# A change to a kernel

A Trainium2 kernel in Tile for eight cores. Each change is traced through the code before it is run; then its result is given, and at the end why.

## The inputs

From the reference program:

~~~python
D_MODEL = 1024
BATCH = 1
SEQ = 512
DEPTH = 1
CHUNK = 64
HEAD_DIM = 64
SWA_Q_HEADS = 8
SWA_KV_HEADS = 2
SWA_WINDOW = 128
WINDOW_CHUNKS = SWA_WINDOW // CHUNK
SWA_BLOCK = 128
FOX_HEADS = 4
SB_HEADS = 4
ATTN_BLOCK = 128
MIX_HEADS = SWA_Q_HEADS + FOX_HEADS + SB_HEADS
MIX_WIDTH = MIX_HEADS * HEAD_DIM
A_Q = SWA_Q_HEADS * HEAD_DIM
A_KV = SWA_KV_HEADS * HEAD_DIM
B_W = FOX_HEADS * HEAD_DIM
C_W = SB_HEADS * HEAD_DIM
IN_SPLITS = (A_Q, A_KV, A_KV, B_W, B_W, B_W, FOX_HEADS, C_W, C_W, C_W)
IN_WIDTH = A_Q + 2 * A_KV + 3 * B_W + FOX_HEADS + 3 * C_W
N_EXPERTS = 32
TOP_K = 4
D_EXPERT = D_MODEL
SWIGLU_LIMIT = 7.0
SWIGLU_ALPHA = 1.702
EXPERT_BLOCK = 256
EPS = 1e-5
kernel_name = "hybrid_chunk_causal_swa_fox_stickbreak_moe"
_drawn_inputs = setup_float32
def setup_float32(seed: int = 0) -> dict:
    key = jax.random.key(0)
    ks = jax.random.split(key, 20)
    nrm = lambda k, shape, s: jax.random.normal(k, shape, jnp.float32) * s
    d = D_MODEL
    return {
        "x": nrm(ks[0], (BATCH, SEQ, d), 1.0),
        "c": nrm(ks[1], (BATCH, d), 1.0),
        "norm1_gain": 1.0 + nrm(ks[2], (DEPTH, d), 0.05),
        "norm2_gain": 1.0 + nrm(ks[3], (DEPTH, d), 0.05),
        "ada_w": nrm(ks[4], (DEPTH, d, 6 * d), 0.5 * d ** -0.5),
        "ada_b": nrm(ks[5], (DEPTH, 6 * d), 0.02),
        "w_in": nrm(ks[6], (DEPTH, d, IN_WIDTH), d ** -0.5),
        "attn_sinks": nrm(ks[7], (DEPTH, SWA_Q_HEADS), 1.0),
        "forget_bias": 1.0 + nrm(ks[8], (DEPTH, FOX_HEADS), 0.5),
        "mix_out_gain": 1.0 + nrm(ks[9], (DEPTH, MIX_WIDTH), 0.05),
        "w_out": nrm(ks[10], (DEPTH, MIX_WIDTH, d), MIX_WIDTH ** -0.5),
        "router_w": nrm(ks[11], (DEPTH, d, N_EXPERTS), d ** -0.5),
        "router_b": nrm(ks[12], (DEPTH, N_EXPERTS), 0.01),
        "expert_w_gate_up": nrm(ks[13], (DEPTH, N_EXPERTS, d, 2 * D_EXPERT), d ** -0.5),
        "expert_b_gate_up": nrm(ks[14], (DEPTH, N_EXPERTS, 2 * D_EXPERT), 0.02),
        "expert_w_down": nrm(ks[15], (DEPTH, N_EXPERTS, D_EXPERT, d), D_EXPERT ** -0.5),
        "expert_b_down": nrm(ks[16], (DEPTH, N_EXPERTS, d), 0.02),
        "final_gain": 1.0 + nrm(ks[17], (d,), 0.05),
    }
def setup_float32(seed=0):
    import zlib
    import numpy as np
    out = dict(_drawn_inputs(seed))
    spreads = {}
    factors = {'attn_sinks': 64.0,
     'mix_out_gain': 2.738,
     'router_b': 12.698,
     'expert_b_gate_up': 8.0,
     'expert_b_down': 21.518}
    for name, (base, spread) in spreads.items():
        noise = np.random.default_rng([zlib.crc32(name.encode()), seed]).standard_normal(out[name].shape)
        drawn = base * np.exp(spread * noise) if base else spread * noise
        out[name] = __import__('jax').numpy.asarray(drawn.astype(out[name].dtype))
    for name, factor in factors.items():
        out[name] = (out[name] * factor).astype(out[name].dtype)
    return out
def setup_inputs():
    return {k: jnp.asarray(v).astype(jnp.bfloat16) for k, v in setup_float32(0).items()}
~~~

## The kernel

This version passes the check below. Parts that the changes do not touch are left out, as marked.

~~~python
import concourse.bass as bass
import concourse.tile as tile
from concourse import mybir
BF = mybir.dt.bfloat16
F32 = mybir.dt.float32
I32 = mybir.dt.int32
ALU = mybir.AluOpType
ACT = mybir.ActivationFunctionType
AXX = mybir.AxisListType.X
AXES = ("core_a", "core_b", "hbm")
GROUPS = [list(range(8))]
EPS = 1e-5
NEG = -1.0e30
C0 = 96
C1 = 128
NE = 32
HW = 1056
def input_shard_spec():
    return {
        "ada_w": (None, None, AXES),
        "ada_b": (None, AXES),
    }
def kernel(tc, ins, outs):
    nc = tc.nc
    out = outs[0]
    V, S, P, T = nc.vector, nc.scalar, nc.gpsimd, nc.tensor
    ds = bass.ds
    def bc(ap, shape):
        return ap.broadcast_to(shape)
    def mid(ap, n):
        return ap.unsqueeze(1).broadcast_to([ap.shape[0], n, ap.shape[1]])
    def last(ap, n):
        return ap.unsqueeze(2).broadcast_to([ap.shape[0], ap.shape[1], n])
    from contextlib import ExitStack
    with ExitStack() as es:
        con = es.enter_context(tc.sbuf_pool(name="con", bufs=1))
        wt = es.enter_context(tc.sbuf_pool(name="wt", bufs=7))
# ... lines 38 to 43 left out
        def ps(shape, dt=F32, tag="ps"):
            cnt[0] += 1
            return pools["p"].tile(shape, dt, name=f"ps{cnt[0]}", tag=tag)
        def ct(shape, dt, name):
            return con.tile(shape, dt, name=name)
        ET = mybir.EngineType
        ALL = {ET.PE, ET.DVE, ET.Activation, ET.Pool, ET.SP}
        NOSYNC = mybir.DependencyInfo(mybir.DependencyClass.NoSync, mybir.DependencyReason.DATA)
        SYNC = mybir.DependencyInfo(mybir.DependencyClass.Sync, mybir.DependencyReason.DATA)
# ... lines 53 to 55 left out
        def bulk(out_, in_, depth=None):
            i = nc.sync.dma_start(out=out_, in_=in_)
            depth = depth or flight[0]
            if len(hist) >= depth:
                tc.add_manual_dep(i.ins, hist[-depth], SYNC, reason="few loads in flight")
            if gate[0] is not None:
                tc.add_manual_dep(i.ins, gate[0], SYNC, reason="behind the exchange")
                gate[0] = None
            hist.append(i.ins.name)
        S.preload_act_table_set("natural_log_exp_and_others")
        att = ExitStack()
        at = att.enter_context(tc.sbuf_pool(name="at", bufs=1))
        aw = att.enter_context(tc.sbuf_pool(name="aw", bufs=2))
        pools["p"] = att.enter_context(tc.psum_pool(name="ppa", bufs=1))
        LO, HI = slice(0, 64), slice(64, 128)
        def a_(shape, dt, name, tag=None):
            return at.tile(shape, dt, name=name, tag=tag or name)
        def rsqrt(dst, src, scale):
            S.activation(out=dst, in_=src, func=ACT.Ln, scale=scale, bias=epst[0:src.shape[0], :])
            S.activation(out=dst, in_=dst, func=ACT.Exp, scale=-0.5)
        man = tc.manual_schedule(engines=ALL)
# ... lines 77 to 92 left out
        ada = wt.tile([128, 8, 768], BF, name="ada", tag="u")
# ... lines 94 to 96 left out
        win = wt.tile([128, 8, 580], BF, name="win", tag="u")
        wv = ins["w_in"][0].rearrange("(k p) n -> p k n", p=128)
        def win_load(dst, src):
            bulk(win[:, :, dst:dst + 64], wv[:, :, ds(src, 64)])
        nc.sync.dma_start(out=win[:, :, 448:452], in_=wv[:, :, 1536:1540], allow_slow_non_contiguous=True)
# ... lines 102 to 115 left out
        idb = ct([128, 128], BF, "idb")
        V.tensor_copy(idb[:], idf[:])
        io = ct([128, 128], F32, "io")
        P.iota(io[:], pattern=[[1, 128]], base=0, channel_multiplier=0, allow_small_or_imprecise_dtypes=True)
        k512 = aw.tile([128, 2, 512], F32, name="k512", tag="k512", bufs=1)
        P.iota(k512[:], pattern=[[-256, 2], [1, 512]], base=0, channel_multiplier=0, allow_small_or_imprecise_dtypes=True)
        di = aw.tile([128, 128], F32, name="di", tag="f2")
# ... lines 123 to 141 left out
        KB = a_([128, 576], BF, "KB")
# ... lines 143 to 148 left out
        S.activation(out=ce_[:], in_=ccol[:], func=ACT.Exp, scale=-1.0)
        V.tensor_scalar(out=ce_[:], in0=ce_[:], scalar1=1.0, scalar2=None, op0=ALU.add)
        V.reciprocal(ce_[:], ce_[:])
        ca = ct([128, 8], BF, "ca")
        V.tensor_mul(out=ca[:], in0=ce_[:], in1=ccol[:])
# ... lines 154 to 164 left out
        def mod_half(q):
            for j in range(6):
                for k in range(4):
                    T.matmul(pm[q][:, j:j + 1], lhsT=ada[:, 4 * q + k, 128 * j:128 * j + 128], rhs=ca[:, 4 * q + k:4 * q + k + 1], start=(k == 0), stop=(k == 3))
        def xn_T(b):
            for k in range(8):
                T.transpose(xnT[k // 2][:, k % 2, 128 * b:128 * b + 128], xn[:, b, 128 * k:128 * k + 128], idb[:])
# ... lines 172 to 179 left out
        V.tensor_add(out=mods[:], in0=pm[1][:, 0:6], in1=mods[:])
# ... lines 181 to 183 left out
        V.tensor_add(out=modr[:], in0=pmt[:], in1=adab[:])
        modall = ct([48, 128], F32, "modall")
        with tc.collective(replica_groups=GROUPS, shared_outs=[modall[:]], sems=1) as cc:
            inc = cc.remote_dma_broadcast_einops(modall[:], modr[:], remote_sem=cc.sems[0], repeat="R j p -> S (R j) p")
            cc.wait_inc(cc.sems[0], inc, acquire=[modall[:]])
        xs = a_([128, 8, 512], BF, "xs", "xh")
        for q in range(4):
# ... lines 191 to 198 left out
        V.tensor_scalar(out=half32[:], in0=io[:, ds(half, 1)], scalar1=32.0, scalar2=None, op0=ALU.mult)
        slope = ct([128, 1], F32, "slope")
        V.tensor_copy(slope[:], slt[:, ds(pid, 1)])
        S.activation(out=di[:], in_=di[:], func=ACT.Abs)
        wbias = a_([128, 4, 128], BF, "wbias")
        V.tensor_scalar(out=wbias[:], in0=mid(di[:], 4), scalar1=slope[:], scalar2=None, op0=ALU.mult)
        V.memset(wbias[0:64, 0, 64:128], NEG)
        V.tensor_add(out=qi[:], in0=qi[:], in1=half32[:])
        fmask = a_([128, 2, 512], BF, "fmask")
        V.tensor_scalar(out=fmask[:], in0=k512[:], scalar1=qi[:], scalar2=NEG, op0=ALU.is_gt, op1=ALU.mult)
        smi = aw.tile([128, 4, 8, 32], F32, name="smi", tag="k512", bufs=1)
# ... lines 210 to 219 left out
        V.scalar_tensor_tensor(out=a1[:], in0=mc[:, 8:16], scalar=1.0, in1=ncol[:, 0:8], op0=ALU.add, op1=ALU.mult)
# ... lines 221 to 228 left out
        V.scalar_tensor_tensor(out=a2[:], in0=mc[:, 32:40], scalar=1.0, in1=ncol[:, 8:16], op0=ALU.add, op1=ALU.mult)
        smask = a_([128, 4, 256], BF, "smask")
        V.tensor_scalar(out=smask[:], in0=smi[:].rearrange("p b s i -> p b (s i)"), scalar1=half32[:], scalar2=NEG, op0=ALU.is_ge, op1=ALU.mult)
# ... lines 232 to 235 left out
        wout = wt.tile([128, 8, 1024], BF, name="wout", tag="u")
# ... lines 237 to 240 left out
        def load_gu(e, nm, q):
            gv = ins["expert_w_gate_up"][0, ds(e, 1), :, :].rearrange("o (k p) n -> p (o k) n", p=128)
            w = wt.tile([128, 4, 2048], BF, name=f"wg{nm}{q}", tag="u")
            for k in range(4):
                bulk(w[:, k, :], gv[:, 4 * q + k, :])
            return w
        def load_dn(e, nm, gate_at=None):
            wd = wt.tile([128, 8, 1024], BF, name=f"wd{nm}", tag="u")
            dv = ins["expert_w_down"][0, ds(e, 1), :, :].rearrange("o (k p) n -> p (o k) n", p=128)
            for k in range(0, 8, 2):
                if gate_at and gate_at[0] == k:
                    gate[0] = gate_at[1]
                bulk(wd[:, k:k + 2, :], dv[:, k:k + 2, :])
            return wd
        def load_expert(e, nm):
            return [load_gu(e, nm, q) for q in range(2)], load_dn(e, nm)
        mgr = ct([16, 64], BF, "mgr")
# ... lines 258 to 292 left out
        def proj(p_, c0):
            for k in range(8):
                T.matmul(p_[:], lhsT=win[:, k, c0:c0 + 128], rhs=hT[:, k, :], start=(k == 0), stop=(k == 7))
# ... lines 296 to 302 left out
        S.activation(out=fya[:], in_=fy[:], func=ACT.Abs)
        S.activation(out=fya[:], in_=fya[:], func=ACT.Exp, scale=-1.0)
        S.activation(out=fya[:], in_=fya[:], func=ACT.Ln, bias=1.0)
        lf = ct([128, 4], F32, "lf")
        V.scalar_tensor_tensor(out=lf[:], in0=fy[:], scalar=0.0, in1=fya[:], op0=ALU.min, op1=ALU.subtract)
        lfh = ct([128, 4, 2], BF, "lfh")
        V.tensor_copy(lfh[:, :, 0], lf[:])
        V.tensor_sub(out=lfh[:, :, 1], in0=lf[:], in1=lfh[:, :, 0])
# ... lines 311 to 316 left out
        QS = a_([64, 256], BF, "QS")
        V.tensor_scalar(out=QS[:].rearrange("p (s i) -> p s i", i=32), in0=pC[0:64, :].rearrange(hv, h=2, i=32)[:, :, ds(half, 1), :].rearrange("p s o i -> p s (o i)"), scalar1=0.125, scalar2=None, op0=ALU.mult)
        KS = a_([64, 512], BF, "KS")
# ... lines 320 to 323 left out
        for hb in (1, 0):
# ... lines 325 to 330 left out
            az = aw.tile([128, 2, n], F32, name=f"az{hb}", tag=f"az{hb}", bufs=1)
# ... lines 332 to 339 left out
        QF = a_([128, 256], BF, "QF")
        V.tensor_scalar(out=QF[64:128, :].rearrange("p (s i) -> p s i", i=32), in0=pA[64:128, :].rearrange(hv, h=2, i=32)[:, :, ds(half, 1), :].rearrange("p s o i -> p s (o i)"), scalar1=0.125, scalar2=None, op0=ALU.mult)
        QA = a_([64, 512], BF, "QA")
# ... lines 343 to 353 left out
        V.tensor_reduce(out=wm[:], in_=pw[:], axis=AXX, op=ALU.max)
        V.tensor_scalar(out=wm[:], in0=wm[:], scalar1=snk[:], scalar2=-1.0, op0=ALU.max, op1=ALU.mult)
        wpr = aw.tile([128, 4, 128], F32, name="wpr", tag="f2")
# ... lines 357 to 360 left out
        S.activation(out=wsn[:], in_=wm[:], func=ACT.Exp, bias=snk[:])
# ... lines 362 to 387 left out
        def head_norm(dst, po, r, n, nm, bank):
            osq = aw.tile([128, 512], BF, name=f"osq{nm}", tag="b1", bufs=8)
            S.activation(out=osq[r, 0:n], in_=po, func=ACT.Square)
            pn = ps([128, 512], F32, bank)
            T.matmul(pn[r, 0:n], lhsT=onesb[r, 0:64], rhs=osq[r, 0:n], start=True, stop=True)
            ors = aw.tile([128, 512], F32, name=f"ors{nm}", tag="f2")
            S.activation(out=ors[r, 0:n], in_=pn[r, 0:n], func=ACT.Ln, scale=1.0 / 64, bias=epst[r, :])
            S.activation(out=ors[r, 0:n], in_=ors[r, 0:n], func=ACT.Exp, scale=-0.5)
            return V.tensor_mul(out=dst, in0=po, in1=ors[r, 0:n])
        poS = ps([128, 256], F32, "B6")
        for b in range(4):
            T.matmul(poS[HI, q0[b // 2]:256], lhsT=vv[:, b, 128:192], rhs=aT[b // 2][:, b % 2, :], start=(b == 0), stop=(b == 3), skip_group_check=True)
        fn = []
        for i in range(2):
            n = 256 * (i + 1)
            fm = aw.tile([128, 1], F32, name=f"fm{i}", tag="fm")
            V.tensor_reduce(out=fm[:], in_=pf[i][:, 0:n], axis=AXX, op=ALU.max, negate=True)
            fs = aw.tile([128, 1], F32, name=f"fs{i}", tag="fs")
            fp = aw.tile([128, 512], BF, name=f"fp{i}", tag="b1", bufs=8)
            S.activation(out=fp[:, 0:n], in_=pf[i][:, 0:n], func=ACT.Exp, bias=fm[:], accum_out=fs[:])
            V.reciprocal(fs[:], fs[:])
            f_ = aw.tile([128, 512], BF, name=f"fn{i}", tag="b1", bufs=8)
            V.tensor_scalar(out=f_[:, 0:n], in0=fp[:, 0:n], scalar1=fs[:], scalar2=None, op0=ALU.mult)
            fn.append(f_)
        V.tensor_add(out=wsum[:], in0=wsum[:], in1=wsn[:])
        V.reciprocal(wsum[:], wsum[:])
        wpn = aw.tile([128, 4, 128], BF, name="wpn", tag="b1", bufs=8)
        V.tensor_mul(out=wpn[:], in0=wpr[:], in1=last(wsum[:], 128))
        pwt = ps([128, 4, 128], BF, "B3")
        for j in range(4):
            T.transpose(pwt[:, j, :], wpn[:, j, :], idb[:])
        wpT = aw.tile([128, 4, 128], BF, name="wpT", tag="b1", bufs=8)
        V.tensor_copy(wpT[:], pwt[:])
# ... lines 421 to 425 left out
        for i in range(2):
            nb = 2 * (i + 1)
            pft = ps([128, 4, 128], BF, f"B{2 + 2 * i}")
            for b in range(nb):
                T.transpose(pft[:, b, :], fn[i][:, 128 * b:128 * b + 128], idb[:])
            ft = aw.tile([128, 4, 128], BF, name=f"ft{i}", tag="b1", bufs=8)
            V.tensor_copy(ft[:, 0:nb, :], pft[:, 0:nb, :])
# ... lines 433 to 441 left out
        rco = a_([128, 8, 64], BF, "rco")
        with tc.collective(replica_groups=GROUPS, shared_outs=[rco[:]], sems=1) as cc:
            inc = cc.remote_dma_broadcast_einops(rco[:], pay[:], remote_sem=cc.sems[0], rearrange="R p S f -> S p R f")
            cc.wait_inc(cc.sems[0], inc, acquire=[rco[:]])
        plc = ps([64, 32], F32, "B4")
        for k in range(8):
            T.matmul(plc[:], lhsT=mc[:, 24 + k:25 + k].broadcast_to([128, 64]), rhs=rwf[:, k, :], start=(k == 0), stop=(k == 7))
        lgc = a_([64, 32], F32, "lgc")
        V.tensor_add(out=lgc[:], in0=plc[:], in1=rbb[:])
        man = tc.manual_schedule(engines=ALL - {ET.SP})
        man.__enter__()
        hall = ct([128, 4, HW], BF, "hall")
        ccx = tc.collective(replica_groups=GROUPS, shared_outs=[hall[:]], sems=1)
        cc = ccx.__enter__()
        on = a_([128, 8, 64], BF, "on")
        V.tensor_mul(out=on[LO, :, :], in0=rco[LO, :, :], in1=last(mg[LO, 0:8], 64))
        for a in range(2):
            (V if a else P).tensor_mul(out=on[HI, 4 * a:4 * a + 4, :].rearrange("p t (h i) -> p (t h) i", h=2), in0=rco[HI, :, 32 * a:32 * a + 32], in1=last(mg[HI, 8 * a:8 * a + 8], 32))
        x2T = ct([128, 8, 64], F32, "x2T")
        x2a = a_([128, 8, 64], F32, "x2a")
# ... lines 462 to 467 left out
        for d in range(8):
            po = pop[d // 4][:, d % 4, :]
            for k in range(8):
                T.matmul(po, lhsT=wout[:, k, 128 * d:128 * d + 128], rhs=on[:, k, :], start=(k == 0), stop=(k == 7))
        for q in range(2):
            r = slice(4 * q, 4 * q + 4)
            V.tensor_mul(out=x2T[:, r, :], in0=pop[q][:], in1=last(mc[:, 16 + 4 * q:20 + 4 * q], 64))
            V.tensor_add(out=x2T[:, r, :], in0=x2T[:, r, :], in1=xT[:, r, :])
            S.activation(out=sq[:, r, :], in_=x2T[:, r, :], func=ACT.Square)
            V.tensor_mul(out=x2a[:, r, :], in0=x2T[:, r, :], in1=last(a2[:, r], 64))
            S.copy(x2b[:, r, :], x2a[:, r, :])
            for d in range(4 * q, 4 * q + 4):
                T.matmul(prs[:], lhsT=sq[:, d, :], rhs=onesb[:, 0:1], start=(d == 0), stop=(d == 7))
            for d in range(4 * q, 4 * q + 4):
                T.matmul(plg[:], lhsT=x2a[:, d, :], rhs=rwf[:, d, :], start=(d == 0), stop=(d == 7))
            for d in range(4):
                T.transpose(ph2[q][:, d, :], x2b[:, 4 * q + d, :], idb[:])
        rs2 = ct([64, 1], F32, "rs2")
        rsqrt(rs2[:], prs[:], 1.0 / 1024)
        lg = ct([64, 32], F32, "lg")
        V.scalar_tensor_tensor(out=lg[:], in0=plg[:], scalar=rs2[:], in1=lgc[:], op0=ALU.mult, op1=ALU.add)
        m8 = ct([64, 8], F32, "m8")
        V.max(out=m8[:], in_=lg[:])
        nm = ct([64, 1], F32, "nm")
        V.tensor_scalar(out=nm[:], in0=m8[:, 0:1], scalar1=-1.0, scalar2=None, op0=ALU.mult)
        ge = ct([64, 32], F32, "ge")
        last_exp = S.activation(out=ge[:], in_=lg[:], func=ACT.Exp, bias=nm[:])
        hp = a_([64, HW], BF, "hp")
        phf = [p_[:].rearrange("p a b -> p (a b)") for p_ in ph2]
        S.mul(hp[:, 512:1024], phf[1], rs2[:])
        V.tensor_scalar(out=hp[:, 0:512], in0=phf[0], scalar1=rs2[:], scalar2=None, op0=ALU.mult)
        gm = ct([64, 32], F32, "gm")
        gs = ct([64, 1], F32, "gs")
        V.scalar_tensor_tensor(out=gm[:], in0=lg[:], scalar=m8[:, 3:4], in1=ge[:], op0=ALU.is_ge, op1=ALU.mult, accum_out=gs[:])
        V.reciprocal(gs[:], gs[:])
        gf = ct([64, 32], BF, "gf")
        V.tensor_scalar(out=gf[:], in0=gm[:], scalar1=gs[:], scalar2=None, op0=ALU.mult)
        last_hp = V.tensor_copy(hp[:, 1024:1056], gf[:])
        inc = cc.remote_dma_broadcast_einops(hall[:], hp[:], remote_sem=cc.sems[0], repeat="R (b p) f -> S (R p) b f", sizes={"b": 4, "p": 16})
        cc.wait_inc(cc.sems[0], inc, acquire=[hall[:]])
        ccx.__exit__(None, None, None)
        pre_sig = S.preload_act_table_set("sigmoid_and_others")
        tc.add_manual_dep(pre_sig.ins, last_exp.ins.name, NOSYNC, reason="table order")
        man.__exit__(None, None, None)
        gate[0] = last_hp.ins.name
        wg1.append(load_gu(pid * 4 + 1, "1", 1))
        weights.append((wg1, load_dn(pid * 4 + 1, "1")))
        att.close()
        big = es.enter_context(tc.sbuf_pool(name="big", bufs=1, reuse_waits="tile"))
        wk = es.enter_context(tc.sbuf_pool(name="wk", bufs=2, reuse_waits="tile"))
        pools["p"] = es.enter_context(tc.psum_pool(name="ppm", bufs=8, reuse_waits="tile"))
        weights += [load_expert(pid * 4 + i, f"{i}") for i in (2, 3)]
        man = tc.manual_schedule(engines={ET.DVE, ET.PE, ET.Activation})
        man.__enter__()
        g2b = big.tile([128, 1024], F32, name="g2b")
        for dh in range(2):
            pg2 = ps([128, 512])
            for k in range(4):
                g = 40 + 4 * dh + k
                T.matmul(pg2[:, 128 * k:128 * k + 128], lhsT=idf[0:48, g:g + 1].broadcast_to([48, 128]), rhs=modall[:], start=True, stop=True)
            S.copy(g2b[:, 512 * dh:512 * dh + 512], pg2[:])
        def bias_cols(rows, nr, nm):
            pb = ps([128, 2, nr], BF)
            rv = rows[0:nr, :].rearrange("p (m two) -> p two m", two=2)
            for t in range(2):
                T.transpose(pb[:, t, :], rv[:, t, :], idb[0:nr, 0:nr])
            b = big.tile([128, 2, nr], F32, name=nm)
            V.tensor_copy(b[:, 0, :], pb[:, 0, :])
            V.tensor_scalar(out=b[:, 1, :], in0=pb[:, 1, :], scalar1=1.0, scalar2=None, op0=ALU.add)
            return b
        bcol = bias_cols(brow, 32, "bcol")
        pgt = ps([32, 64], BF)
        T.transpose(pgt[:], gf[:], idb[0:64, 0:64])
        gT = big.tile([32, 64], BF, name="gT")
        V.tensor_copy(gT[:], pgt[:])
        base = big.tile([128, 512], F32, name="base")
        pbd = ps([128, 512])
        for dh in range(2):
            T.matmul(pbd[64 * dh:64 * dh + 64, :], lhsT=gT[:], rhs=bdn[:, 512 * dh:512 * dh + 512], start=True, stop=True)
        for dh in range(2):
            r = slice(64 * dh, 64 * dh + 64)
            V.tensor_mul(out=base[r, :], in0=pbd[r, :], in1=g2b[r, 512 * dh:512 * dh + 512])
        px2 = ps([128, 512])
        for dh in range(2):
            for k in range(4):
                T.transpose(px2[64 * dh:64 * dh + 64, 128 * k:128 * k + 128], x2T[:, 4 * dh + k, :], idf[:])
        x2 = wk.tile([128, 512], F32, name="x2", tag="g_")
        S.copy(x2[:], px2[:])
        V.tensor_add(out=base[:], in0=base[:], in1=x2[:])
        pair = big.tile([128, 128], F32, name="pair")
# ... lines 558 to 561 left out
        for i in range(5):
            T.matmul(pwu2[:], lhsT=idb[:], rhs=wg0[0][:, 0, 0:512], start=True, stop=True)
        G = hall[:, :, 1024:1056]
        mk = big.tile([128, 4, 32], BF, name="mk")
        V.tensor_scalar(out=mk[:], in0=G, scalar1=0.0, scalar2=None, op0=ALU.is_gt)
        ppos = ps([128, 5, 32])
        for b in range(4):
            for b2 in range(b):
                T.matmul(ppos[:, b, :], lhsT=onesb[:], rhs=mk[:, b2, :], start=(b2 == 0), stop=False)
            T.matmul(ppos[:, b, :], lhsT=triU[:], rhs=mk[:, b, :], start=(b == 0), stop=True)
        for b2 in range(4):
            T.matmul(ppos[:, 4, :], lhsT=onesb[:], rhs=mk[:, b2, :], start=(b2 == 0), stop=(b2 == 3))
        t1 = big.tile([128, 4, 32], F32, name="t1")
        V.tensor_scalar(out=t1[:], in0=mk[:], scalar1=-1.0, scalar2=1.0e5, op0=ALU.add, op1=ALU.mult)
        pos = big.tile([128, 4, 32], F32, name="pos")
        V.tensor_add(out=pos[:], in0=ppos[:, 0:4, :], in1=t1[:])
        posl = big.tile([128, 4, 4], F32, name="posl")
        V.tensor_copy(posl[:], pos[:, :, ds(pid * 4, 4)])
        gl = big.tile([128, 4, 4], F32, name="gl")
        V.tensor_copy(gl[:], hall[:, :, ds(pid * 4 + 1024, 4)])
        def build_slots(n, pcol, nm):
            Ss = wk.tile([128, 4, n], BF, name=f"S{nm}", tag="Ss")
            for b in range(4):
                V.tensor_scalar(out=Ss[:, b, :], in0=io[:, 0:n], scalar1=pcol(b), scalar2=None, op0=ALU.is_equal)
            return Ss
        def gated(Sg, Ss, gcol):
            for b in range(4):
                P.tensor_scalar(out=Sg[:, b, :], in0=Ss[:, b, :], scalar1=gcol(b), scalar2=None, op0=ALU.mult)
        def back(Sg, nm):
            pt = ps([128, 4, 128], BF)
            for b in range(4):
                T.transpose(pt[:, b, :], Sg[:, b, :], idb[:])
            ST = big.tile([128, 512], BF, name=f"ST{nm}")
            S.copy(ST[:].rearrange("n (r b p) -> n b r p", r=8, b=4), pt[:].rearrange("n b (r p) -> n b r p", r=8))
            return ST
        def gather_mm(Ss, n, nm):
            Xg = wk.tile([128, 8, C1], BF, name=f"Xg{nm}", tag="Xg")
            pgs = []
            for k2 in range(2):
                pg = ps([128, 4, 128])
                pgs.append(pg)
                for kk in range(4):
                    k = 4 * k2 + kk
                    for b in range(4):
                        T.matmul(pg[:, kk, 0:n], lhsT=hall[:, b, 128 * k:128 * k + 128], rhs=Ss[:, b, :], start=(b == 0), stop=(b == 3))
            return Xg, pgs
        def gather_out(Xg, pgs, n):
            for k2 in range(2):
                V.tensor_add(out=Xg[:, 4 * k2:4 * k2 + 4, 0:n], in0=pgs[k2][:, :, 0:n], in1=last(mc[:, 24 + 4 * k2:28 + 4 * k2], n))
        sigs = [None]
        def hidden_mm(Xg, wg, q, n):
            wgv = [g[:].rearrange("p k (m two) -> p k two m", two=2) for g in wg]
            pgl = [ps([128, 4, 128]) for _ in range(2)]
            for t in range(2):
                for jj in range(4):
                    j = 4 * q + jj
                    for k in range(8):
                        T.matmul(pgl[t][:, jj, 0:n], lhsT=wgv[k // 4][:, k % 4, t, 128 * j:128 * j + 128], rhs=Xg[:, k, 0:n], start=(k == 0), stop=(k == 7))
            return pgl
        def hidden_out(act, pgl, bcol, bo, q, n, nm):
            gl_ = wk.tile([128, 4, C1], F32, name=f"g{nm}{q}", tag="g_")
            ll_ = wk.tile([128, 4, C1], F32, name=f"l{nm}{q}", tag="l_")
            for jj in range(4):
                j = bo + 4 * q + jj
                V.tensor_scalar(out=gl_[:, jj, 0:n], in0=pgl[0][:, jj, 0:n], scalar1=bcol[:, 0, j:j + 1], scalar2=7.0, op0=ALU.add, op1=ALU.min)
            sg = wk.tile([128, 4, C1], F32, name=f"s{nm}{q}", tag="s_", bufs=1)
            sigs[0] = S.activation(out=sg[:, :, 0:n], in_=gl_[:, :, 0:n], func=ACT.Sigmoid, scale=1.702)
            for jj in range(4):
                j = bo + 4 * q + jj
                V.tensor_scalar(out=ll_[:, jj, 0:n], in0=pgl[1][:, jj, 0:n], scalar1=bcol[:, 1, j:j + 1], scalar2=8.0, op0=ALU.add, op1=ALU.min)
            V.scalar_tensor_tensor(out=ll_[:, :, 0:n], in0=ll_[:, :, 0:n], scalar=-6.0, in1=gl_[:, :, 0:n], op0=ALU.max, op1=ALU.mult)
            V.tensor_mul(out=act[:, 4 * q:4 * q + 4, 0:n], in0=ll_[:, :, 0:n], in1=sg[:, :, 0:n])
        def new_act(nm):
            return wk.tile([128, 8, C1], BF, name=f"act{nm}", tag="act")
        def down(act, wd, n, nm):
            Y = big.tile([n, 1024], BF, name=f"Y{nm}")
            py = [ps([n, 512]) for _ in range(2)]
            for j in range(8):
                for dh in range(2):
                    T.matmul(py[dh][:], lhsT=act[:, j, 0:n], rhs=wd[:, j, 512 * dh:512 * dh + 512], start=(j == 0), stop=(j == 7))
            for dh in range(2):
                V.tensor_mul(out=Y[:, 512 * dh:512 * dh + 512], in0=py[dh][:], in1=g2b[0:n, 512 * dh:512 * dh + 512])
            return Y
        YT = big.tile([128, 8, 4 * C0], BF, name="YT")
        Sgs = big.tile([128, 4, 4 * C0], BF, name="Sgs")
        def down_mm(act, wd, py, js):
            for j in js:
                for m in range(8):
                    T.matmul(py[m // 4][:, m % 4, :], lhsT=wd[:, j, 128 * m:128 * m + 128], rhs=act[:, j, 0:C0], start=(j == 0 and m % 4 == 0), stop=(j == 7), skip_group_check=True)
        def down_out(py, i):
            for q in range(2):
                V.tensor_mul(out=YT[:, 4 * q:4 * q + 4, C0 * i:C0 * i + C0], in0=py[q][:], in1=last(mc[:, 40 + 4 * q:44 + 4 * q], C0))
        def chunk(u):
            r = slice(128 * u, 128 * u + 128)
            pY = ps([128, 8, 128], BF)
            for m in range(8):
                T.transpose(pY[:, m, :], YT[:, m, r], idb[:])
            Y = big.tile([128, 1024], BF, name=f"Yc{u}")
            S.copy(Y[:], pY[:].rearrange("p a b -> p (a b)"))
            return Y, back(Sgs[:, :, r], f"c{u}")
        def slots(i):
            Ss = build_slots(C0, lambda b: posl[:, b, i:i + 1], f"{i}")
            gated(Sgs[:, :, C0 * i:C0 * i + C0], Ss, lambda b: gl[:, b, i:i + 1])
            return Ss
        S_cur = slots(0)
        X_cur, pg_cur = gather_mm(S_cur, C0, "0")
        gather_out(X_cur, pg_cur, C0)
        S_cur = slots(1)
        nx = big.tile([128, 32], F32, name="nx")
        cn = big.tile([128, 32], F32, name="cn")
        V.tensor_copy(cn[:], ppos[:, 4, :])
        V.tensor_scalar(out=nx[:], in0=cn[:], scalar1=float(C0), scalar2=None, op0=ALU.is_gt)
        for i in range(1, 4):
            V.scalar_tensor_tensor(out=nx[:], in0=cn[:], scalar=float(C0 + i * C1), in1=nx[:], op0=ALU.is_gt, op1=ALU.add)
        cum = [big.tile([128, 32], F32, name=f"cum{i}") for i in range(2)]
        src = nx
        for i, st in enumerate((1, 2, 4, 8, 16)):
            dst = cum[i % 2]
            V.tensor_copy(dst[:, 0:st], src[:, 0:st])
            V.tensor_add(out=dst[:, st:32], in0=src[:, st:32], in1=src[:, 0:32 - st])
            src = dst
        ci = src
        ce = big.tile([128, 32], F32, name="cexc")
        V.tensor_sub(out=ce[:], in0=ci[:], in1=nx[:])
        def extra_select(r):
            idx = wk.tile([128, 1], F32, name=f"xi{r}", tag="xi")
            V.tensor_scalar(out=idx[:], in0=pidf[:], scalar1=8.0 * r, scalar2=None, op0=ALU.add)
            sl = wk.tile([128, 32], F32, name=f"xs{r}", tag="xs")
            V.tensor_scalar(out=sl[:], in0=ci[:], scalar1=idx[:], scalar2=None, op0=ALU.is_gt)
            V.scalar_tensor_tensor(out=sl[:], in0=ce[:], scalar=idx[:], in1=sl[:], op0=ALU.is_le, op1=ALU.mult)
            tmp = wk.tile([128, 32], F32, name=f"xt{r}", tag="xt")
            ex = wk.tile([128, 1], F32, name=f"xe{r}", tag="xe")
            V.scalar_tensor_tensor(out=tmp[:], in0=sl[:], scalar=1.0, in1=io[:, 0:32], op0=ALU.mult, op1=ALU.mult, accum_out=ex[:])
            exi = wk.tile([128, 1], I32, name=f"xei{r}", tag="xei")
            V.tensor_copy(exi[:], ex[:])
            cx = wk.tile([128, 1], F32, name=f"xc{r}", tag="xc")
            V.scalar_tensor_tensor(out=tmp[:], in0=sl[:], scalar=1.0, in1=ce[:], op0=ALU.mult, op1=ALU.mult, accum_out=cx[:])
            bs = wk.tile([128, 1], F32, name=f"xb{r}", tag="xb")
            V.tensor_sub(out=bs[:], in0=idx[:], in1=cx[:])
            V.tensor_scalar(out=bs[:], in0=bs[:], scalar1=float(C1), scalar2=float(C0), op0=ALU.mult, op1=ALU.add)
            t4 = wk.tile([128, 4, 32], F32, name=f"x4{r}", tag="x4")
            V.tensor_mul(out=t4[:], in0=pos[:], in1=mid(sl[:], 4))
            px = wk.tile([128, 4], F32, name=f"xp{r}", tag="xp")
            V.tensor_reduce(out=px[:], in_=t4[:], axis=AXX, op=ALU.add)
            V.tensor_scalar(out=px[:], in0=px[:], scalar1=bs[:], scalar2=None, op0=ALU.subtract)
            t5 = wk.tile([128, 4, 32], F32, name=f"x5{r}", tag="x4")
            V.tensor_mul(out=t5[:], in0=G, in1=mid(sl[:], 4))
            gx = wk.tile([128, 4], F32, name=f"xg{r}", tag="xg")
            V.tensor_reduce(out=gx[:], in_=t5[:], axis=AXX, op=ALU.add)
            return exi, px, gx
        def extra_weights(exi, r):
            ev = nc.sync.value_load(exi[0:1, 0:1], min_val=0, max_val=31)
            br = wk.tile([8, 256], BF, name=f"xbr{r}", tag="xbr")
            nc.sync.dma_start(out=br[:], in_=ins["expert_b_gate_up"][0, ds(ev, 1), :].rearrange("e (j m) -> (e j) m", m=256))
            return load_expert(ev, f"x{r}"), br
        def extra_slots(px, gx, r):
            Ss = build_slots(C1, lambda b: px[:, b:b + 1], f"x{r}")
            Sg = wk.tile([128, 4, C1], BF, name=f"Sgx{r}", tag="Sg", bufs=1)
            gated(Sg, Ss, lambda b: gx[:, b:b + 1])
            return Ss, Sg
        def extra_ffn(w, br, Xg, r):
            bx = bias_cols(br, 8, f"bx{r}")
            act = new_act(f"x{r}")
            for q in range(2):
                hidden_out(act, hidden_mm(Xg, w[0], q, C1), bx, 0, q, C1, f"x{r}")
            return down(act, w[1], C1, f"x{r}")
        tiles = []
        for i in range(4):
            wg, wd = weights[i]
            act = new_act(f"{i}")
            hidden_out(act, hidden_mm(X_cur, wg, 0, C0), bcol, 8 * i, 0, C0, f"{i}")
            if i >= 2:
                tiles.append(chunk(i - 2))
            if i == 0:
                exi, px, gx = extra_select(0)
            elif i < 3:
                S_cur = slots(i + 1)
            else:
                S_cur, Sgx = extra_slots(px, gx, 0)
            pq = hidden_mm(X_cur, wg, 1, C0)
            py = [ps([128, 4, C0]) for _ in range(2)]
            down_mm(act, wd, py, range(4))
            hidden_out(act, pq, bcol, 8 * i, 1, C0, f"{i}")
            n = C0 if i < 3 else C1
            X_cur, pg = gather_mm(S_cur, n, f"{i + 1}")
            gather_out(X_cur, pg, n)
            down_mm(act, wd, py, range(4, 8))
            down_out(py, i)
            if i == 2:
                wx, brx = extra_weights(exi, 0)
        def scatter(po, s, tl, first=True, end=True, cols=slice(0, 512)):
            for i, (Y, ST) in enumerate(tl):
                for dh in range(2):
                    T.matmul(po[64 * dh:64 * dh + 64, :], lhsT=ST[:, 64 * s:64 * s + 64], rhs=Y[:, 512 * dh + cols.start:512 * dh + cols.stop], start=(first and i == 0), stop=(end and i == len(tl) - 1), skip_group_check=True)
        part0 = big.tile([128, 8, 512], BF, name="part0")
        po = [ps([128, 512]) for _ in range(4)]
        for s in range(4):
            scatter(po[s], s, tiles[0:2], end=False)
        tiles.append(chunk(2))
        STx = back(Sgx, "x0")
        for s in range(8):
            if s < 4:
                scatter(po[s], s, tiles[2:3], first=False)
                p_ = po[s]
            else:
                p_ = ps([128, 512])
                scatter(p_, s, tiles)
            if s % 2:
                V.tensor_copy(part0[:, s, :], p_[:])
            else:
                S.copy(part0[:, s, :], p_[:])
        rcv = [wt.tile([128, 8, 256], BF, name=f"rcv{c}", tag="u") for c in range(2)]
        ccx = tc.collective(replica_groups=GROUPS, shared_outs=[r_[:] for r_ in rcv], sems=2)
        cc = ccx.__enter__()
        xt = (extra_ffn(wx, brx, X_cur, 0), STx)
        part = [big.tile([128, 8, 256], BF, name=f"part{c + 1}") for c in range(2)]
        incs = []
        for c in range(2):
            cs = slice(256 * c, 256 * c + 256)
            for s2 in range(4):
                po = ps([128, 2, 256])
                for u in range(2):
                    s = 2 * s2 + u
                    if u:
                        T.matmul(po[:, u, :], lhsT=idb[:], rhs=part0[:, s, cs], start=True, stop=False, skip_group_check=True)
                    scatter(po[:, u, :], s, [xt], first=(u == 0), cols=cs)
                S.copy(part[c][:, 2 * s2 + 1, :], po[:, 1, :])
                V.tensor_add(out=part[c][:, 2 * s2, :], in0=po[:, 0, :], in1=part0[:, 2 * s2, cs])
            incs.append(cc.remote_dma_broadcast_einops(rcv[c][:], part[c][:], remote_sem=cc.sems[c], rearrange="R p S f -> S p R f"))
        pre_ln = S.preload_act_table_set("natural_log_exp_and_others")
        pr = ps([128, 512])
        T.matmul(pr[:], lhsT=idf[:], rhs=base[:], start=True, stop=False, skip_group_check=True)
        pwu = ps([128, 512])
        for i in range(5):
            T.matmul(pwu[:], lhsT=idb[:], rhs=part[1][:, 6:8, :].rearrange("p a f -> p (a f)"), start=True, stop=True)
        fsq = wk.tile([128, 512], F32, name="fsq", tag="l_")
        fss = big.tile([128, 2], F32, name="fss")
        prg = wk.tile([128, 512], F32, name="prg", tag="g_")
        pfs = ps([128, 1])
        for c in range(2):
            cs = slice(256 * c, 256 * c + 256)
            cc.wait_inc(cc.sems[c], incs[c], acquire=[rcv[c][:]])
            for r in range(8):
                T.matmul(pr[:, cs], lhsT=idb[:], rhs=rcv[c][:, r, :], start=False, stop=(r == 7), skip_group_check=True)
            S.activation(out=fsq[:, cs], in_=pr[:, cs], func=ACT.Square, accum_out=fss[:, c:c + 1])
            V.tensor_mul(out=prg[:, cs], in0=pr[:, cs], in1=fg2[:, cs])
        ccx.__exit__(None, None, None)
        for c in range(2):
            T.matmul(pfs[:], lhsT=pair[:], rhs=fss[:, c:c + 1], start=(c == 0), stop=(c == 1))
        frs = big.tile([128, 1], F32, name="frs")
        rsqrt(frs[:], pfs[:], 1.0 / 1024)
        yo = big.tile([128, 512], BF, name="yo")
        V.tensor_scalar(out=yo[:, 0:352], in0=prg[:, 0:352], scalar1=frs[:], scalar2=None, op0=ALU.mult)
        S.mul(yo[:, 352:512], prg[:, 352:512], frs[:])
        man.__exit__(None, None, None)
        fin = wt.tile([128, 8, 512], BF, name="fin", tag="u")
        with tc.collective(replica_groups=GROUPS, shared_outs=[fin[:]], sems=1) as cc:
            inc = cc.remote_dma_broadcast_einops(fin[:], yo[:], remote_sem=cc.sems[0], repeat="R p f -> S p R f")
            cc.wait_inc(cc.sems[0], inc, acquire=[fin[:]])
        ov = out[0].rearrange("(r q) (h f) -> q h r f", q=64, h=2)
        for h in range(2):
            nc.sync.dma_start(out=ov[:, h, :, :], in_=fin[64 * h:64 * h + 64, :, :])
~~~

## The check

Each version is built for the chip and then run in the instruction-level simulator with its race detector on. The run must end, and the outputs must be finite and agree with the reference within bounds. A version can fail by a data race, a semaphore race, a deadlock, NaN or inf, wrong values, a read of memory that it has not written, or a refusal by the build. The simulator fills memory that was never written with NaN and refuses most reads of bytes that still belong to an earlier tile. Tile gives a tile its slot at its first write; tiles of one tag take their slots in the order in which the code first writes them, while other ready work may be reordered; a deadlock over slots is found when the kernel is built.

## Change 1, to the kernel above

~~~diff
--- before.py
+++ after.py
@@ -579,19 +579,18 @@
         V.tensor_copy(posl[:], pos[:, :, ds(pid * 4, 4)])
         gl = big.tile([128, 4, 4], F32, name="gl")
         V.tensor_copy(gl[:], hall[:, :, ds(pid * 4 + 1024, 4)])
-        def build_slots(n, pcol, nm):
+        def build_slots(n, pcols, nm):
             Ss = wk.tile([128, 4, n], BF, name=f"S{nm}", tag="Ss")
-            for b in range(4):
-                V.tensor_scalar(out=Ss[:, b, :], in0=io[:, 0:n], scalar1=pcol(b), scalar2=None, op0=ALU.is_equal)
+            V.tensor_tensor(out=Ss[:], in0=mid(io[:, 0:n], 4), in1=last(pcols, n), op=ALU.is_equal)
             return Ss
         def gated(Sg, Ss, gcol):
             for b in range(4):
                 P.tensor_scalar(out=Sg[:, b, :], in0=Ss[:, b, :], scalar1=gcol(b), scalar2=None, op0=ALU.mult)
-        def back(Sg, nm):
+        def back(Sg, nm, tag=None):
             pt = ps([128, 4, 128], BF)
             for b in range(4):
                 T.transpose(pt[:, b, :], Sg[:, b, :], idb[:])
-            ST = big.tile([128, 512], BF, name=f"ST{nm}")
+            ST = big.tile([128, 512], BF, name=f"ST{nm}", tag=tag or f"ST{nm}")
             S.copy(ST[:].rearrange("n (r b p) -> n b r p", r=8, b=4), pt[:].rearrange("n b (r p) -> n b r p", r=8))
             return ST
         def gather_mm(Ss, n, nm):
@@ -626,21 +625,23 @@
                 V.tensor_scalar(out=gl_[:, jj, 0:n], in0=pgl[0][:, jj, 0:n], scalar1=bcol[:, 0, j:j + 1], scalar2=7.0, op0=ALU.add, op1=ALU.min)
             sg = wk.tile([128, 4, C1], F32, name=f"s{nm}{q}", tag="s_", bufs=1)
             sigs[0] = S.activation(out=sg[:, :, 0:n], in_=gl_[:, :, 0:n], func=ACT.Sigmoid, scale=1.702)
+            V.tensor_mul(out=gl_[:, :, 0:n], in0=gl_[:, :, 0:n], in1=sg[:, :, 0:n])
             for jj in range(4):
                 j = bo + 4 * q + jj
                 V.tensor_scalar(out=ll_[:, jj, 0:n], in0=pgl[1][:, jj, 0:n], scalar1=bcol[:, 1, j:j + 1], scalar2=8.0, op0=ALU.add, op1=ALU.min)
-            V.scalar_tensor_tensor(out=ll_[:, :, 0:n], in0=ll_[:, :, 0:n], scalar=-6.0, in1=gl_[:, :, 0:n], op0=ALU.max, op1=ALU.mult)
-            V.tensor_mul(out=act[:, 4 * q:4 * q + 4, 0:n], in0=ll_[:, :, 0:n], in1=sg[:, :, 0:n])
+            V.scalar_tensor_tensor(out=act[:, 4 * q:4 * q + 4, 0:n], in0=ll_[:, :, 0:n], scalar=-6.0, in1=gl_[:, :, 0:n], op0=ALU.max, op1=ALU.mult)
         def new_act(nm):
             return wk.tile([128, 8, C1], BF, name=f"act{nm}", tag="act")
         def down(act, wd, n, nm):
-            Y = big.tile([n, 1024], BF, name=f"Y{nm}")
+            Y = big.tile([n, 1024], BF, name=f"Y{nm}", tag="Yx")
             py = [ps([n, 512]) for _ in range(2)]
             for j in range(8):
                 for dh in range(2):
                     T.matmul(py[dh][:], lhsT=act[:, j, 0:n], rhs=wd[:, j, 512 * dh:512 * dh + 512], start=(j == 0), stop=(j == 7))
-            for dh in range(2):
-                V.tensor_mul(out=Y[:, 512 * dh:512 * dh + 512], in0=py[dh][:], in1=g2b[0:n, 512 * dh:512 * dh + 512])
+            for c in range(2):
+                for dh in range(2):
+                    f = slice(512 * dh + 256 * c, 512 * dh + 256 * c + 256)
+                    V.tensor_mul(out=Y[:, f], in0=py[dh][:, 256 * c:256 * c + 256], in1=g2b[0:n, f])
             return Y
         YT = big.tile([128, 8, 4 * C0], BF, name="YT")
         Sgs = big.tile([128, 4, 4 * C0], BF, name="Sgs")
@@ -651,38 +652,46 @@
         def down_out(py, i):
             for q in range(2):
                 V.tensor_mul(out=YT[:, 4 * q:4 * q + 4, C0 * i:C0 * i + C0], in0=py[q][:], in1=last(mc[:, 40 + 4 * q:44 + 4 * q], C0))
-        def chunk(u):
-            r = slice(128 * u, 128 * u + 128)
+        def chunk_Y(u, parts=1):
             pY = ps([128, 8, 128], BF)
             for m in range(8):
-                T.transpose(pY[:, m, :], YT[:, m, r], idb[:])
+                T.transpose(pY[:, m, :], YT[:, m, 128 * u:128 * u + 128], idb[:])
             Y = big.tile([128, 1024], BF, name=f"Yc{u}")
-            S.copy(Y[:], pY[:].rearrange("p a b -> p (a b)"))
-            return Y, back(Sgs[:, :, r], f"c{u}")
+            pv = pY[:].rearrange("p a b -> p (a b)")
+            if parts == 2:
+                V.tensor_copy(Y[:, 512:1024], pv[:, 512:1024])
+                S.copy(Y[:, 0:512], pv[:, 0:512])
+            else:
+                S.copy(Y[:], pv)
+            return Y
+        def chunk(u):
+            return chunk_Y(u), back(Sgs[:, :, 128 * u:128 * u + 128], f"c{u}")
         def slots(i):
-            Ss = build_slots(C0, lambda b: posl[:, b, i:i + 1], f"{i}")
+            Ss = build_slots(C0, posl[:, :, i], f"{i}")
             gated(Sgs[:, :, C0 * i:C0 * i + C0], Ss, lambda b: gl[:, b, i:i + 1])
             return Ss
         S_cur = slots(0)
         X_cur, pg_cur = gather_mm(S_cur, C0, "0")
         gather_out(X_cur, pg_cur, C0)
         S_cur = slots(1)
-        nx = big.tile([128, 32], F32, name="nx")
-        cn = big.tile([128, 32], F32, name="cn")
-        V.tensor_copy(cn[:], ppos[:, 4, :])
-        V.tensor_scalar(out=nx[:], in0=cn[:], scalar1=float(C0), scalar2=None, op0=ALU.is_gt)
-        for i in range(1, 4):
-            V.scalar_tensor_tensor(out=nx[:], in0=cn[:], scalar=float(C0 + i * C1), in1=nx[:], op0=ALU.is_gt, op1=ALU.add)
-        cum = [big.tile([128, 32], F32, name=f"cum{i}") for i in range(2)]
-        src = nx
-        for i, st in enumerate((1, 2, 4, 8, 16)):
-            dst = cum[i % 2]
-            V.tensor_copy(dst[:, 0:st], src[:, 0:st])
-            V.tensor_add(out=dst[:, st:32], in0=src[:, st:32], in1=src[:, 0:32 - st])
-            src = dst
-        ci = src
-        ce = big.tile([128, 32], F32, name="cexc")
-        V.tensor_sub(out=ce[:], in0=ci[:], in1=nx[:])
+        def extra_counts():
+            nx = big.tile([128, 32], F32, name="nx")
+            cn = big.tile([128, 32], F32, name="cn")
+            V.tensor_copy(cn[:], ppos[:, 4, :])
+            V.tensor_scalar(out=nx[:], in0=cn[:], scalar1=float(C0), scalar2=None, op0=ALU.is_gt)
+            for i in range(1, 4):
+                V.scalar_tensor_tensor(out=nx[:], in0=cn[:], scalar=float(C0 + i * C1), in1=nx[:], op0=ALU.is_gt, op1=ALU.add)
+            cum = [big.tile([128, 32], F32, name=f"cum{i}") for i in range(2)]
+            src = nx
+            for i, st in enumerate((1, 2, 4, 8, 16)):
+                dst = cum[i % 2]
+                V.tensor_copy(dst[:, 0:st], src[:, 0:st])
+                V.tensor_add(out=dst[:, st:32], in0=src[:, st:32], in1=src[:, 0:32 - st])
+                src = dst
+            ci = src
+            ce = big.tile([128, 32], F32, name="cexc")
+            V.tensor_sub(out=ce[:], in0=ci[:], in1=nx[:])
+            return ci, ce
         def extra_select(r):
             idx = wk.tile([128, 1], F32, name=f"xi{r}", tag="xi")
             V.tensor_scalar(out=idx[:], in0=pidf[:], scalar1=8.0 * r, scalar2=None, op0=ALU.add)
@@ -715,7 +724,7 @@
             nc.sync.dma_start(out=br[:], in_=ins["expert_b_gate_up"][0, ds(ev, 1), :].rearrange("e (j m) -> (e j) m", m=256))
             return load_expert(ev, f"x{r}"), br
         def extra_slots(px, gx, r):
-            Ss = build_slots(C1, lambda b: px[:, b:b + 1], f"x{r}")
+            Ss = build_slots(C1, px[:], f"x{r}")
             Sg = wk.tile([128, 4, C1], BF, name=f"Sgx{r}", tag="Sg", bufs=1)
             gated(Sg, Ss, lambda b: gx[:, b:b + 1])
             return Ss, Sg
@@ -732,11 +741,9 @@
             hidden_out(act, hidden_mm(X_cur, wg, 0, C0), bcol, 8 * i, 0, C0, f"{i}")
             if i >= 2:
                 tiles.append(chunk(i - 2))
-            if i == 0:
-                exi, px, gx = extra_select(0)
-            elif i < 3:
+            if 0 < i < 3:
                 S_cur = slots(i + 1)
-            else:
+            elif i == 3:
                 S_cur, Sgx = extra_slots(px, gx, 0)
             pq = hidden_mm(X_cur, wg, 1, C0)
             py = [ps([128, 4, C0]) for _ in range(2)]
@@ -745,6 +752,11 @@
             n = C0 if i < 3 else C1
             X_cur, pg = gather_mm(S_cur, n, f"{i + 1}")
             gather_out(X_cur, pg, n)
+            if i == 0:
+                ci, ce = extra_counts()
+                exi, px, gx = extra_select(0)
+                cti = big.tile([128, 1], I32, name="cti")
+                V.tensor_copy(cti[:], ci[:, 31:32])
             down_mm(act, wd, py, range(4, 8))
             down_out(py, i)
             if i == 2:
@@ -754,13 +766,16 @@
                 for dh in range(2):
                     T.matmul(po[64 * dh:64 * dh + 64, :], lhsT=ST[:, 64 * s:64 * s + 64], rhs=Y[:, 512 * dh + cols.start:512 * dh + cols.stop], start=(first and i == 0), stop=(end and i == len(tl) - 1), skip_group_check=True)
         part0 = big.tile([128, 8, 512], BF, name="part0")
-        po = [ps([128, 512]) for _ in range(4)]
-        for s in range(4):
+        STc2 = back(Sgs[:, :, 256:384], "c2")
+        STx = back(Sgx, "x0")
+        po = [ps([128, 512]) for _ in range(5)]
+        for s in range(2):
+            scatter(po[s], s, tiles, end=False)
+        tiles.append((chunk_Y(2, 2), STc2))
+        for s in range(2, 5):
             scatter(po[s], s, tiles[0:2], end=False)
-        tiles.append(chunk(2))
-        STx = back(Sgx, "x0")
         for s in range(8):
-            if s < 4:
+            if s < 5:
                 scatter(po[s], s, tiles[2:3], first=False)
                 p_ = po[s]
             else:
@@ -770,6 +785,25 @@
                 V.tensor_copy(part0[:, s, :], p_[:])
             else:
                 S.copy(part0[:, s, :], p_[:])
+        man.__exit__(None, None, None)
+        def more(r):
+            exi, px, gx = extra_select(r)
+            w, br = extra_weights(exi, r)
+            Ss, Sg = extra_slots(px, gx, r)
+            Xg, pg = gather_mm(Ss, C1, f"x{r}")
+            gather_out(Xg, pg, C1)
+            tl = [(extra_ffn(w, br, Xg, r), back(Sg, f"x{r}", "STm"))]
+            for s in range(8):
+                po = ps([128, 512])
+                scatter(po, s, tl)
+                V.tensor_add(out=part0[:, s, :], in0=po[:], in1=part0[:, s, :])
+        total = nc.values_load(cti[0:1, 0:1], min_val=0, max_val=24)
+        with tc.If(total > 8):
+            more(1)
+        with tc.If(total > 16):
+            more(2)
+        man = tc.manual_schedule(engines={ET.DVE, ET.PE, ET.Activation})
+        man.__enter__()
         rcv = [wt.tile([128, 8, 256], BF, name=f"rcv{c}", tag="u") for c in range(2)]
         ccx = tc.collective(replica_groups=GROUPS, shared_outs=[r_[:] for r_ in rcv], sems=2)
         cc = ccx.__enter__()
@@ -814,10 +848,10 @@
         V.tensor_scalar(out=yo[:, 0:352], in0=prg[:, 0:352], scalar1=frs[:], scalar2=None, op0=ALU.mult)
         S.mul(yo[:, 352:512], prg[:, 352:512], frs[:])
         man.__exit__(None, None, None)
-        fin = wt.tile([128, 8, 512], BF, name="fin", tag="u")
-        with tc.collective(replica_groups=GROUPS, shared_outs=[fin[:]], sems=1) as cc:
-            inc = cc.remote_dma_broadcast_einops(fin[:], yo[:], remote_sem=cc.sems[0], repeat="R p f -> S p R f")
-            cc.wait_inc(cc.sems[0], inc, acquire=[fin[:]])
+        fin = [wt.tile([64, 8, 512], BF, name=f"fin{h}", tag="u") for h in range(2)]
         ov = out[0].rearrange("(r q) (h f) -> q h r f", q=64, h=2)
-        for h in range(2):
-            nc.sync.dma_start(out=ov[:, h, :, :], in_=fin[64 * h:64 * h + 64, :, :])
+        with tc.collective(replica_groups=GROUPS, shared_outs=[f_[:] for f_ in fin], sems=2) as cc:
+            incs = [cc.remote_dma_broadcast_einops(fin[h][:], yo[64 * h:64 * h + 64, :], remote_sem=cc.sems[h], repeat="R p f -> S p R f") for h in range(2)]
+            for h in range(2):
+                cc.wait_inc(cc.sems[h], incs[h], acquire=[fin[h][:]])
+                nc.sync.dma_start(out=ov[:, h, :, :], in_=fin[h][:])
~~~

### Trace

1. The hunks, in order.
 - `build_slots`: four `tensor_scalar` become one `tensor_tensor` on `[128,4,n]`; tag "Ss".
 - `back` gains a tag argument.
 - `hidden_out`: `gl_` is multiplied by `sg` in place, and `act` is written by the last op.
 - `down`: Y gets tag "Yx", and its write is cut into four pieces.
 - `chunk` is split into `chunk_Y` and `back`; with `parts=2` V and S each copy half of one PSUM bank.
 - `extra_counts` and `extra_select(0)` move behind `gather_out` in trip 0; `cti` is new.
 - The scatter head is reordered, with five `po` tiles.
 - The manual schedule closes, two `tc.If` blocks call `more`, and it opens again.
 - `fin` becomes two `[64,8,512]` tiles with two semaphores.

2. `build_slots`. `mid(io[:, 0:n], 4)` gives [128,4,n]. `last(posl[:, :, i], n)` takes a [128,4] view with step 4 and gives [128,4,n], with step 0 innermost. `px[:]` is [128,4] as well. Element (p,b,j) compares `io[p,j]` with column b, which is what the old loop compared. Both inputs are F32 in SBUF starting at partition 0, so the two-input quadrant hazard does not arise. It closes.

3. `hidden_out`. The old product was max(ll,-6)·gl, then times sg; the new one is gl·sg, then max(ll,-6) times that. The factors are the same. Could V overwrite `gl_` while S still reads it? The new `V.tensor_mul` reads `sg`, the result of the very activation that reads `gl_`, so the data dependency orders them. The second loop reads `pgl[1]`, whose bank is released later than before, but V waits only on S there, and S needs only `gl_`, already written. There is no cycle.

4. `extra_counts` moved: does `ppos`, held longer, starve the eight PSUM slots? First writes in trip 0 are `pgl` (2), `pq` (2), `py` (2), then the gather's `pg` (2). `pgl` is read out by `hidden_out(act, ...)` for q=0, before `down_mm(act, wd, py, range(4))` can use `act`. `pq` is read by the second `hidden_out`, before `gather_out` on V. With `ppos` 1, `pq` 2, `py` 2, `pg` 2 the peak is 7 of 8.

5. A harder form of that question: `py[1]` is the eighth "ps" tile after `ppos` (pg 2, pgl 2, pq 2, py 2). Under strict rotation it would take `ppos`'s slot, while V's read of `ppos` stands behind `gather_out`, which stands behind PE's `down_mm`. That would be a cycle. Slots, however, come from a free pool at first write, and at that point the two `pgl` banks and the earlier `pg` banks have been read by V. A free slot exists, so the cycle needs a rotation that is not the allocator's rule.

6. The values of the moved block. `cn` reads `ppos[:, 4, :]`, written before the loop. The scan steps 1,2,4,8,16 write cum0, cum1, cum0, cum1, cum0, so `ci` is cum0 and column 31 is the total. `extra_select(0)` follows `ci, ce = extra_counts()` in the same branch. `exi` is first read at i=2 and `px, gx` at i=3; both follow trip 0. In trip 0 the gather uses `S_cur = slots(1)`, as before; trips 1 and 2 make slots 2 and 3; trip 3 calls `extra_slots`. The schedule of slots is whole.

7. The scatter head. `STc2` reads Sgs columns 256:384, complete after `slots(3)` at i=2. `STx` reads `Sgx`, written at i=3. `tiles` holds two entries when `s in range(2)` scatters it with `end=False`; then the third is appended, and s=2..4 use `tiles[0:2]`. In the last loop s<5 adds `tiles[2:3]` with `first=False`; s=5,6,7 scatter all three. Each s gets all three tiles once. PSUM: two `pt`, `po[0..1]`, `pY`, `po[2..4]` are eight, and the `pt` banks are freed by S copies that wait for nothing later. For s=5, po[0] has been read out by then.

8. `chunk_Y(2, 2)`: V reads `pv[:, 512:1024]` and S reads `pv[:, 0:512]`. The tile is 8·128·2 = 2048 bytes, so both sit in one bank, and the Trainium skill's PSUM page calls even read against read of one bank × quadrant a collision. Tile, though, serializes any same-bank pair of two engines within a tensor, and both go through `pY`. That closes the race; only time is lost.

9. `down`: for c, dh the slices 512dh+256c cover 0:1024 once, and `py[dh]` columns match. "Yx" has one slot: Yx1 and Yx2 end their use within `more`, and Yx0 is written after both blocks.

10. `more`: do long-lived tiles block it? `wx` holds 3 of 7 "u" slots until the later `extra_ffn`; `more(1)` takes 3, making 6, and `more(2)` reuses those. "Xg" has 2: `X_cur` keeps one, and x1 then x2 use the other. "xbr" is the same. "Sg" has one, whose Sgx0 is finished by `STx = back(Sgx, "x0")`, now ahead of the blocks. "STm" has one and is used serially. Every wait is for something earlier.

11. The blocks' values: `total` comes from `cti`, written in trip 0. For r=1 `idx` is pid+8; where no column is selected, `px` is -bs and matches no slot. The before version has no second round and passes, which suggests a total of at most 8 on these inputs, with both blocks skipped. `bulk` in the second block may name a load of the first in `add_manual_dep`; `flight` is set in lines left out, and nothing printed shows the builder refusing such an edge.

12. `part0` is read-modified by V in `more` and read afterwards by PE and V; Tile tracks it. The `rcv` tiles still come after, in free "u" slots.

13. `fin`: `yo[64h:64h+64, :]` goes to partitions 0..63 of `fin[h]`, each [64,8,512], with its own `cc.sems[h]` and `acquire`. The store reads `fin[h][:]` into `ov[:, h, :, :]`, [64,8,512]. `modall` already shows the broadcast moving rows to other partitions. The store stands behind its own wait, as the reads of `rcv` do. Two semaphores mean neither wait can be met by the other's increments.

14. Space: `big` gains "STm" (1 KiB) and `cti`, which is small, and the total cannot be formed.

15. Weighing: no fault was followed to a failure. The riskiest access is the late read `V.tensor_copy(cn[:], ppos[:, 4, :])`, closed by the peak of seven banks and `hidden_out` freeing `pgl` first; next are the skipped blocks with their cross-block dependencies. The forecast is a pass, with some doubt left for a build-time cycle.

Verdict before the run: it passes the check (chance of passing: 73 in 100).

### Result

The version passed the check.

## Why change 1 passed

A near version deadlocked:

~~~text
concourse.bass_interp.DeadlockException: Deadlock detected!
Tile xbr1_2368 (needed by I-2334, BassTileConditionalBlock from kernel.py::801) is waiting for a slot of tag 'xbr' of pool 'wk' (bufs=2); only 1 of that tag's slots is held (by xbr0_1920), but this control-flow block can't start until as many are free as its body uses.
If the tiles on a line above must be live at the same time, raise bufs= for their tag or give some of them another tag.
Core 0, ins I-2986, InstRemoteDMABroadcastHostgenTriggerAnt from kernel.py::809 deadlocked waiting for instruction I-2705, InstDMACopy from kernel.py::57 to start in instruction I-2986
[cut]
~~~

From that version to this one:

~~~diff
--- before.py
+++ after.py
@@ -801,6 +801,6 @@
         with tc.If(total > 8):
             more(1)
-            with tc.If(total > 16):
-                more(2)
+        with tc.If(total > 16):
+            more(2)
         man = tc.manual_schedule(engines={ET.DVE, ET.PE, ET.Activation})
         man.__enter__()
~~~

The riskiest point is the slot supply of the two conditional blocks. The message states the deciding rule: a control-flow block cannot start until as many slots of a tag are free as its body uses. `xbr` has two slots in `wk`, and `brx` (`xbr0`) holds one, because `extra_ffn(wx, brx, X_cur, 0)` reads it only after the blocks.

In the near version `more(2)` stands inside the first `tc.If`, so the outer body writes both `xbr1` and `xbr2` and needs two free slots. The message counts one slot held, by `xbr0_1920`, so one is free. The block waits for a slot that only later code can release, and the build finds the deadlock.

In this version `with tc.If(total > 16):` stands after the first block, at its level. Each body takes one `xbr` slot and one `Xg` slot, each beside one tile held for the later `extra_ffn`, and each takes three `u` slots beside the three held by `wx`, out of seven. `xbr1` is done when the first block ends, so the second finds its slot. Nested, `u` would also have needed six tiles with at most four slots free; the message names only `xbr`. Whether either arm's values are right when taken is not shown by a printed line.

On a chip. No chip run of this version is shown, and a pass in the simulator leaves that open.

The trace in hindsight. The forecast was right, and step 10 decided it: one held `xbr` and `Xg` slot, and three held `u` slots, leave room for each block in turn. Its closing phrase, "Every wait is for something earlier", is the property that the nested form breaks, though the whole-block slot rule was not stated there. Step 14 leaves out the small tiles `bx1` and `bx2` that `bias_cols` makes in `big` for the two rounds. Step 5 rested on slots coming from a free pool, which is how Tile hands them out, and the pass agrees with it. Step 11 left open the edge that `bulk` may make across the blocks; the build accepted whatever edges arose. Its inference that both blocks are skipped stays likely, not shown.

To carry over. When code goes into or between `tc.If` blocks, count for each tag the slots that the whole body uses, nested blocks included, against `bufs` less the tiles written before the block, not used in it, and read after it.
